# A change to a kernel

A Trainium2 kernel in Tile for eight cores. Each change is traced through the code before it is run; then its result is given, and at the end why.

## The reference

~~~python
import math
import jax, jax.numpy as jnp
from jax import lax
import numpy as np
D_MODEL = 2048
BATCH = 1
SEQ = 256
DEPTH = 1
GRID_W = 64
CTX_LEN = 256
CONV_WIDTH = D_MODEL // 2
CONV_TAPS = 3
N_DIFF_HEADS = 8
DIFF_HEAD_DIM = 64
ATTN_WIDTH = N_DIFF_HEADS * 2 * DIFF_HEAD_DIM
ROPE_THETA = 10000.0
AXIS_ROT = DIFF_HEAD_DIM // 2
Q_BLOCK = 128
RMS_EPS = 1e-6
QK_SCALE = DIFF_HEAD_DIM ** -0.5
A_OFF = 0
Q_OFF = A_OFF + 4 * CONV_WIDTH
K_OFF = Q_OFF + ATTN_WIDTH
V_OFF = K_OFF + ATTN_WIDTH
ZB_OFF = V_OFF + ATTN_WIDTH
G_OFF = ZB_OFF + ATTN_WIDTH
PROJ_COLS = G_OFF + 2 * D_MODEL
kernel_name = "hybrid_shortconv_diffattn_dit_block"
def _rms(x):
    xf = x.astype(jnp.float32)
    return (xf * lax.rsqrt(jnp.mean(xf * xf, axis=-1, keepdims=True) + RMS_EPS)).astype(x.dtype)
def _axial_rope_tables(n_tokens, dtype):
    rows = n_tokens // GRID_W
    row = jnp.repeat(jnp.arange(rows, dtype=jnp.float32), GRID_W)
    col = jnp.tile(jnp.arange(GRID_W, dtype=jnp.float32), rows)
    inv_freq = ROPE_THETA ** (-jnp.arange(0, AXIS_ROT, 2, dtype=jnp.float32) / AXIS_ROT)
    ang_r = row[:, None] * inv_freq
    ang_c = col[:, None] * inv_freq
    ang = jnp.concatenate([ang_r, ang_r, ang_c, ang_c], axis=-1)
    return jnp.cos(ang).astype(dtype), jnp.sin(ang).astype(dtype)
def _rotate_half(y):
    y1, y2 = jnp.split(y, 2, axis=-1)
    return jnp.concatenate([-y2, y1], axis=-1)
def _apply_axial_rope(t, cos, sin):
    tr, tc = jnp.split(t, 2, axis=-1)
    rot = jnp.concatenate([_rotate_half(tr), _rotate_half(tc)], axis=-1)
    return t * cos[:, None, None, :] + rot * sin[:, None, None, :]
def _heads_qk(t):
    return t.reshape(t.shape[0], t.shape[1], N_DIFF_HEADS, 2, DIFF_HEAD_DIM)
def _heads_v(t):
    return t.reshape(t.shape[0], t.shape[1], N_DIFF_HEADS, 2 * DIFF_HEAD_DIM)
def _diff_softmax_mix(q, k, v, lam):
    s = jnp.einsum("bqhcd,bkhcd->bchqk", q, k).astype(jnp.float32)
    p = jax.nn.softmax(s, axis=-1)
    a = p[:, 0] - lam * p[:, 1]
    return jnp.einsum("bhqk,bkhe->bqhe", a.astype(v.dtype), v)
def _latent_diff_attention(q, k_lat, v_lat, k_ctx, v_ctx, lam):
    b, s = q.shape[0], q.shape[1]
    k = jnp.concatenate([k_lat, k_ctx], axis=1)
    v = jnp.concatenate([v_lat, v_ctx], axis=1)
    n_blk = s // Q_BLOCK
    q_blocks = q.reshape(b, n_blk, Q_BLOCK, N_DIFF_HEADS, 2, DIFF_HEAD_DIM).transpose(1, 0, 2, 3, 4, 5)
    out = lax.map(lambda qb: _diff_softmax_mix(qb, k, v, lam), q_blocks)
    return out.transpose(1, 0, 2, 3, 4).reshape(b, s, N_DIFF_HEADS, 2 * DIFF_HEAD_DIM)
def _short_conv_branch(p_a, conv_w, w_out_a):
    xa, gb, gc, za = jnp.split(p_a, 4, axis=-1)
    u = gc * xa
    up = jnp.pad(u, ((0, 0), (1, 1), (0, 0)))
    y = conv_w[0] * up[:, :-2] + conv_w[1] * up[:, 1:-1] + conv_w[2] * up[:, 2:]
    return (gb * y * jax.nn.silu(za)) @ w_out_a
def _diff_attn_out(o, zb, subln_w, lam_init, w_out_b):
    o = _rms(o) * subln_w * (1.0 - lam_init)
    o = o.reshape(o.shape[0], o.shape[1], ATTN_WIDTH)
    return (o * jax.nn.silu(zb)) @ w_out_b
def _merge(y_a, y_b, p_g, w_o):
    g_a, g_b = jnp.split(jax.nn.sigmoid(p_g), 2, axis=-1)
    return (g_a * y_a + g_b * y_b) @ w_o
def setup_float32(seed: int = 0) -> dict:
    key = jax.random.key(0)
    ks = jax.random.split(key, 14)
    f32 = jnp.float32
    x = jax.random.normal(ks[0], (BATCH, SEQ, D_MODEL), f32)
    c = jax.random.normal(ks[1], (BATCH, D_MODEL), f32)
    ctx = jax.random.normal(ks[2], (BATCH, CTX_LEN, D_MODEL), f32)
    c_ctx = jax.random.normal(ks[3], (D_MODEL,), f32)
    w_ada = jax.random.normal(ks[4], (DEPTH, D_MODEL, 3 * D_MODEL), f32) * (0.5 * D_MODEL ** -0.5)
    b_ada = jax.random.normal(ks[5], (DEPTH, 3 * D_MODEL), f32) * 0.01
    w_in = jax.random.normal(ks[6], (DEPTH, D_MODEL, PROJ_COLS), f32) * (D_MODEL ** -0.5)
    conv_w = jax.random.normal(ks[7], (DEPTH, CONV_TAPS, CONV_WIDTH), f32) * (CONV_TAPS ** -0.5)
    diff_lambda = jax.random.normal(ks[8], (DEPTH, 4, DIFF_HEAD_DIM), f32) * 0.1
    subln_w = 1.0 + 0.01 * jax.random.normal(ks[9], (DEPTH, 2 * DIFF_HEAD_DIM), f32)
    w_out_a = jax.random.normal(ks[10], (DEPTH, CONV_WIDTH, D_MODEL), f32) * (CONV_WIDTH ** -0.5)
    w_out_b = jax.random.normal(ks[11], (DEPTH, ATTN_WIDTH, D_MODEL), f32) * (ATTN_WIDTH ** -0.5)
    w_o = jax.random.normal(ks[12], (DEPTH, D_MODEL, D_MODEL), f32) * (D_MODEL ** -0.5)
    final_norm_w = 1.0 + 0.01 * jax.random.normal(ks[13], (D_MODEL,), f32)
    return {"x": x, "c": c, "ctx": ctx, "c_ctx": c_ctx, "w_ada": w_ada, "b_ada": b_ada,
            "w_in": w_in, "conv_w": conv_w, "diff_lambda": diff_lambda, "subln_w": subln_w,
            "w_out_a": w_out_a, "w_out_b": w_out_b, "w_o": w_o, "final_norm_w": final_norm_w}
def reference_float32(x, c, ctx, c_ctx, w_ada, b_ada, w_in, conv_w, diff_lambda, subln_w,
              w_out_a, w_out_b, w_o, final_norm_w):
    cos, sin = _axial_rope_tables(x.shape[1], x.dtype)
    for l in range(DEPTH):
        lam_init = 0.8 - 0.6 * math.exp(-0.3 * l)
        dl = diff_lambda[l].astype(jnp.float32)
        lam = jnp.exp(jnp.sum(dl[0] * dl[1])) - jnp.exp(jnp.sum(dl[2] * dl[3])) + lam_init
        shift, scale, gate = jnp.split(jax.nn.silu(c) @ w_ada[l] + b_ada[l], 3, axis=-1)
        c_shift, c_scale, c_gate = jnp.split(jax.nn.silu(c_ctx) @ w_ada[l] + b_ada[l], 3, axis=-1)
        h = _rms(x) * (1.0 + scale[:, None]) + shift[:, None]
        hc = _rms(ctx) * (1.0 + c_scale) + c_shift
        if l + 1 < DEPTH:
            pc = hc @ w_in[l]
            q_c = _heads_qk(pc[..., Q_OFF:K_OFF]) * QK_SCALE
            k_c = _heads_qk(pc[..., K_OFF:V_OFF])
            v_c = _heads_v(pc[..., V_OFF:ZB_OFF])
            o_c = _diff_softmax_mix(q_c, k_c, v_c, lam)
            y_ac = _short_conv_branch(pc[..., A_OFF:Q_OFF], conv_w[l], w_out_a[l])
            y_bc = _diff_attn_out(o_c, pc[..., ZB_OFF:G_OFF], subln_w[l], lam_init, w_out_b[l])
            ctx_next = ctx + c_gate * _merge(y_ac, y_bc, pc[..., G_OFF:], w_o[l])
        else:
            pkv = hc @ w_in[l][:, K_OFF:ZB_OFF]
            k_c = _heads_qk(pkv[..., :ATTN_WIDTH])
            v_c = _heads_v(pkv[..., ATTN_WIDTH:])
            ctx_next = ctx
        p = h @ w_in[l]
        q = _apply_axial_rope(_heads_qk(p[..., Q_OFF:K_OFF]), cos, sin) * QK_SCALE
        k = _apply_axial_rope(_heads_qk(p[..., K_OFF:V_OFF]), cos, sin)
        v = _heads_v(p[..., V_OFF:ZB_OFF])
        o = _latent_diff_attention(q, k, v, k_c, v_c, lam)
        y_a = _short_conv_branch(p[..., A_OFF:Q_OFF], conv_w[l], w_out_a[l])
        y_b = _diff_attn_out(o, p[..., ZB_OFF:G_OFF], subln_w[l], lam_init, w_out_b[l])
        x = x + gate[:, None] * _merge(y_a, y_b, p[..., G_OFF:], w_o[l])
        ctx = ctx_next
    return _rms(x) * final_norm_w
_drawn_inputs = setup_float32
def setup_float32(seed=0):
    import zlib
    import numpy as np
    out = dict(_drawn_inputs(seed))
    spreads = {}
    factors = {'b_ada': 7.352, 'diff_lambda': 8.0, 'subln_w': 8.0, 'final_norm_w': 5.563}
    for name, (base, spread) in spreads.items():
        noise = np.random.default_rng([zlib.crc32(name.encode()), seed]).standard_normal(out[name].shape)
        drawn = base * np.exp(spread * noise) if base else spread * noise
        out[name] = __import__('jax').numpy.asarray(drawn.astype(out[name].dtype))
    for name, factor in factors.items():
        out[name] = (out[name] * factor).astype(out[name].dtype)
    return out
def setup_inputs():
    return {k: jnp.asarray(v).astype(jnp.bfloat16) for k, v in setup_float32(0).items()}
def reference(**inputs):
    out = reference_float32(**{k: v.astype(jnp.float32) for k, v in inputs.items()})
    return jax.tree.map(lambda v: v.astype(jnp.bfloat16), out)
~~~

## The kernel

This version passes the check below. Lines that stand in the diff are not repeated here, as marked.

~~~python
import math
# ... lines 2 to 7 stand in the diff
T = 256
CW = 1024
Q_OFF = 4096
K_OFF = 5120
V_OFF = 6144
ZB_OFF = 7168
G_OFF = 8192
# ... lines 15 to 20 stand in the diff
    rows = T // 64
    row = np.repeat(np.arange(rows, dtype=np.float32), 64)
    col = np.tile(np.arange(64, dtype=np.float32), rows)
    inv = (10000.0 ** (-np.arange(0, 32, 2, dtype=np.float32) / 32)).astype(np.float32)
    ar, ac = row[:, None] * inv, col[:, None] * inv
    ang = np.concatenate([ar, ar, ac, ac], axis=-1)
    cos, sin = np.cos(ang).T, np.sin(ang).T
    cos = np.concatenate([cos, cos], 0)
    sin = np.concatenate([sin, sin], 0)
    rot = np.zeros((P, P), np.float32)
    for m in range(P):
        base, j = m // 32 * 32, m % 32
        if j < 16:
# ... lines 34 to 51 stand in the diff
        tc.psum_pool(name="pss", bufs=1) as pss,
# ... lines 53 to 126 stand in the diff
        ub_e = tl("ub_e", [P, 8, T])
        m_m = [tl(f"m_m{i}", [P, T]) for i in range(2)]
        m_e = [tl(f"m_e{i}", [P, 8, T]) for i in range(2)]
        z_m = [tl(f"z_m{i}", [P, 256]) for i in range(2)]
# ... lines 131 to 282 stand in the diff
                o1 = tl(f"o1{qt}", [P, 128], f32)
# ... lines 284 to 347 stand in the diff
~~~

## The check

Each version is built for the chip and then run in the instruction-level simulator with its race detector on. The run must end, and the outputs must be finite and agree with the reference within bounds. A version can fail by a data race, a semaphore race, a deadlock, NaN or inf, wrong values, a read of memory that it has not written, or a refusal by the build. The simulator fills memory that was never written with NaN and refuses most reads of bytes that still belong to an earlier tile. Tile gives a tile its slot at its first write; tiles of one tag take their slots in the order in which the code first writes them, while other ready work may be reordered; a deadlock over slots is found when the kernel is built.

## Change 1, to the kernel above

~~~diff
--- before.py
+++ after.py
@@ -2,6 +2,8 @@
 import numpy as np
 import concourse.bass as bass
 from concourse import mybir
+from concourse.kernels.custom_comms.operand import DstId, remote_transfer
+from concourse.libnrt import PhysicalAddress, get_dma_mask_from_physical, logical_to_physical_core_id
 P = 128
 D = 2048
 KT = 16
@@ -15,6 +17,8 @@
 EPS = 1e-6
 LAM_INIT = 0.8 - 0.6 * math.exp(0.0)
 QK = 64 ** -0.5
+LAG = 4
+WARM0, WARM1, WARM2 = 6, 6, 6
 def input_shard_spec():
     return {}
 def _tables():
@@ -34,18 +38,33 @@
             rot[base + j + 16, m] = -1.0
         else:
             rot[base + j - 16, m] = 1.0
-    return np.concatenate([cos, sin, rot, np.eye(P, dtype=np.float32)], 1).astype(mybir.dt.np(mybir.dt.bfloat16))
+    cos, sin, ones = cos, sin, np.ones((P, P), np.float32)
+    return np.concatenate([cos, sin, rot, np.eye(P, dtype=np.float32), ones], 1).astype(mybir.dt.np(mybir.dt.bfloat16))
+def _block_sum():
+    k = np.arange(P)
+    return (k[:, None] % 32 == k[None, :] % 32).astype(np.float32)
+def _peers(arm):
+    node = arm.node_id_4 & 1
+    base = arm.logical - arm.logical % 8
+    return [logical_to_physical_core_id(base + r, node) for r in range(8)], arm.logical % 8
+def _engines(src, dst, n, taken=0):
+    free = get_dma_mask_from_physical(src, dst) & ~taken
+    mine = [e for e in range(15, -1, -1) if free >> e & 1][:n]
+    assert len(mine) == n
+    return sum(1 << e for e in mine)
 def kernel(tc, ins, outs):
     nc = tc.nc
-    bf, f32 = mybir.dt.bfloat16, mybir.dt.float32
+    bf, f32, i32 = mybir.dt.bfloat16, mybir.dt.float32, mybir.dt.int32
     A = mybir.AluOpType
     F = mybir.ActivationFunctionType
+    E = mybir.EngineType
     X = mybir.AxisListType.X
     out = outs[0]
     w_in, w_ada, w_o = ins["w_in"][0], ins["w_ada"][0], ins["w_o"][0]
     w_oa, w_ob = ins["w_out_a"][0], ins["w_out_b"][0]
-    V, S, G, SY = nc.vector, nc.scalar, nc.gpsimd, nc.sync
+    V, S, G, SY, TE = nc.vector, nc.scalar, nc.gpsimd, nc.sync, nc.tensor
     table = nc.inline_tensor(_tables(), name="rope_tab")
+    table32 = nc.inline_tensor(_block_sum(), name="blk_tab")
     with (
         tc.sbuf_pool(name="sb", bufs=1) as sb,
         tc.psum_pool(name="pmm", bufs=4) as pmm,
@@ -53,74 +72,96 @@
         tc.psum_pool(name="ptr", bufs=2) as ptr,
     ):
         pid = SY.partition_id()
+        pid_s = S.partition_id()
         def tl(name, shape, dt=bf, tag=None):
             return sb.tile(shape, dt, name=name, tag=tag or name)
         def mm_tile():
             return pmm.tile([P, 512], f32, name="mm")
-        i32 = mybir.dt.int32
-        def rsqrt(t):
-            shape = list(t.shape)
-            y = sb.tile(shape, f32, name="rsq_y", bufs=2)
-            a = sb.tile(shape, f32, name="rsq_a", bufs=2)
-            V.tensor_scalar(y[:].bitcast(i32), t[:].bitcast(i32), 1, None, A.logical_shift_right)
-            V.tensor_scalar(y[:].bitcast(i32), y[:].bitcast(i32), -1.0, float(0x5F3759DF), A.mult, A.add)
-            for it in range(3):
-                V.tensor_tensor(a[:], y[:], y[:], A.mult)
-                V.tensor_tensor(a[:], a[:], t[:], A.mult)
-                V.tensor_scalar(a[:], a[:], -0.5, 1.5, A.mult, A.add)
-                V.tensor_tensor(t[:] if it == 2 else y[:], y[:], a[:], A.mult)
+        def tr_tile():
+            return ptr.tile([P, 1024], bf, name="tr")
+        def rsqrt16(m, name):
+            a = tl(name + "_a", [P, 1], f32)
+            y = tl(name + "_y", [P, 1], f32)
+            V.tensor_scalar(y[:].bitcast(i32), m.bitcast(i32), -0.5, float(0x5F3759DF), A.mult, A.add)
+            V.scalar_tensor_tensor(a[:], y[:], m, y[:], A.mult, A.mult)
+            V.tensor_scalar(y[:], a[:], -3.0, y[:], A.add, A.mult)
+            V.scalar_tensor_tensor(a[:], y[:], m, y[:], A.mult, A.mult)
+            V.tensor_scalar(y[:], a[:], -12.0, y[:], A.add, A.mult)
+            return y
+        bulk = []
+        def load(dst, src):
+            ins_ = SY.dma_start(out=dst, in_=src)
+            if len(bulk) >= LAG:
+                tc.add_manual_dep(ins_.ins, bulk[-LAG].ins.name,
+                                  mybir.DependencyInfo(mybir.DependencyClass.Sync, mybir.DependencyReason.DATA),
+                                  reason="bounded DMA queue")
+            bulk.append(ins_)
+            return ins_
+        xs = tl("xs", [P, 512])
+        cs = tl("cs", [P, 512])
         cin = tl("cin", [P, 2, KT])
         S.dma_start(out=cin[:, 0], in_=ins["c"][0].rearrange("(p k) -> p k", p=P))
         S.dma_start(out=cin[:, 1], in_=ins["c_ctx"][:].rearrange("(p k) -> p k", p=P))
-        tab = tl("tab", [P, 768])
+        for c in range(4):
+            SY.dma_start(out=xs[32 * c:32 * c + 32], in_=ins["x"][0, bass.ds(pid * 32, 32), c * 512:(c + 1) * 512])
+        tab = tl("tab", [P, 896])
+        blk = tl("blk", [P, P], f32)
         S.dma_start(out=tab[:], in_=table[:, :])
-        cosT, sinT, rot, ident = tab[:, 0:256], tab[:, 256:512], tab[:, 512:640], tab[:, 640:768]
+        S.dma_start(out=blk[:], in_=table32[:, :])
+        cosT, sinT, rot, ident, onesq = tab[:, 0:256], tab[:, 256:512], tab[:, 512:640], tab[:, 640:768], tab[:, 768:896]
+        ones = onesq[0:1, :]
         row = tl("row", [1, 256 + 128 + 256 + 768])
         dl_r, sub_r, fw_r, b_r = row[:, 0:256], row[:, 256:384], row[:, 384:640], row[:, 640:1408]
+        S.dma_start(out=b_r.rearrange("o (s c) -> o s c", s=3),
+                    in_=ins["b_ada"][:].rearrange("o (s c) -> o s c", s=3)[:, :, bass.ds(pid_s * 256, 256)])
+        for c in range(4):
+            S.dma_start(out=cs[32 * c:32 * c + 32], in_=ins["ctx"][0, bass.ds(pid_s * 32, 32), c * 512:(c + 1) * 512])
         S.dma_start(out=dl_r, in_=ins["diff_lambda"].rearrange("l a b -> l (a b)"))
         S.dma_start(out=sub_r, in_=ins["subln_w"][:, :])
-        xs = tl("xs", [64, D], tag="b2")
-        SY.dma_start(out=xs[0:32], in_=ins["x"][0, bass.ds(pid * 32, 32), :])
-        SY.dma_start(out=xs[32:64], in_=ins["ctx"][0, bass.ds(pid * 32, 32), :])
-        wada = tl("wada", [P, KT, 768])
+        S.dma_start(out=fw_r, in_=ins["final_norm_w"][:].unsqueeze(0)[:, bass.ds(pid_s * 256, 256)])
+        cw = tl("cw", [3, P])
+        S.dma_start(out=cw[:], in_=ins["conv_w"][0][:, bass.ds(pid_s * 128, 128)])
+        wada = tl("wada", [P, 3, KT, 256])
         wav = w_ada.rearrange("(p k) c -> p k c", p=P)
-        for s, off in ((0, 2048), (1, 0)):
-            for h in range(2):
-                SY.dma_start(out=wada[:, 8 * h:8 * h + 8, s * 256:(s + 1) * 256],
-                             in_=wav[:, 8 * h:8 * h + 8, bass.ds(pid * 256 + off, 256)])
-        for s, off in ((0, 2048), (1, 0), (2, 4096)):
-            SY.dma_start(out=b_r[:, s * 256:(s + 1) * 256], in_=ins["b_ada"][:, bass.ds(pid * 256 + off, 256)])
-        SY.dma_start(out=fw_r, in_=ins["final_norm_w"][:].unsqueeze(0)[:, bass.ds(pid * 256, 256)])
-        cw = tl("cw", [3, P])
-        SY.dma_start(out=cw[:], in_=ins["conv_w"][0][:, bass.ds(pid * 128, 128)])
+        def load_ada(s):
+            off = (2048, 0, 4096)[s]
+            for q in range(4):
+                load(wada[:, s, 4 * q:4 * q + 4], wav[:, 4 * q:4 * q + 4, bass.ds(pid * 256 + off, 256)])
+        load_ada(0)
+        load_ada(1)
         wiv = w_in.rearrange("(k p) c -> p k c", p=P)
-        names = ["q", "k", "v", "gc", "xa", "za", "gb", "zb"]
-        offs = dict(q=Q_OFF, k=K_OFF, v=V_OFF, zb=ZB_OFF, xa=0, gb=1024, gc=2048, za=3072)
-        wsec = {}
-        for n in names:
-            wsec[n] = tl("w_" + n, [P, KT, 128])
-            for h in range(2):
-                SY.dma_start(out=wsec[n][:, 8 * h:8 * h + 8], in_=wiv[:, 8 * h:8 * h + 8, bass.ds(pid * 128 + offs[n], 128)])
+        par, pair = pid & 1, pid >> 1
+        sec_off = [(Q_OFF, ZB_OFF), (K_OFF, V_OFF), (0, 1024), (2048, 3072)]
+        wsec = []
+        for i, (e, o) in enumerate(sec_off):
+            w = tl(f"w_s{i}", [P, KT, 256])
+            for q in range(4):
+                load(w[:, 4 * q:4 * q + 4], wiv[:, 4 * q:4 * q + 4, bass.ds(pair * 256 + par * (o - e) + e, 256)])
+            wsec.append(w)
         wg = tl("wg", [P, 2, KT, 256])
         for s in range(2):
-            for h in range(4):
-                SY.dma_start(out=wg[:, s, 4 * h:4 * h + 4], in_=wiv[:, 4 * h:4 * h + 4, bass.ds(pid * 256 + G_OFF + s * D, 256)])
+            for q in range(4):
+                load(wg[:, s, 4 * q:4 * q + 4], wiv[:, 4 * q:4 * q + 4, bass.ds(pid * 256 + G_OFF + s * D, 256)])
+        load_ada(2)
+        wo = tl("wo", [P, KT, 256])
+        for q in range(4):
+            load(wo[:, 4 * q:4 * q + 4], w_o.rearrange("(k p) c -> p k c", p=P)[:, 4 * q:4 * q + 4, bass.ds(pid * 256, 256)])
         wout = tl("wout", [P, 2, 8, 256])
         for s, w in ((0, w_oa), (1, w_ob)):
-            SY.dma_start(out=wout[:, s], in_=w.rearrange("(k p) c -> p k c", p=P)[:, :, bass.ds(pid * 256, 256)])
-        for h in range(2):
-            SY.dma_start(out=wada[:, 8 * h:8 * h + 8, 512:768], in_=wav[:, 8 * h:8 * h + 8, bass.ds(pid * 256 + 4096, 256)])
-        wo = tl("wo", [P, KT, 256])
-        for h in range(2):
-            SY.dma_start(out=wo[:, 8 * h:8 * h + 8], in_=w_o.rearrange("(k p) c -> p k c", p=P)[:, 8 * h:8 * h + 8, bass.ds(pid * 256, 256)])
+            for q in range(2):
+                load(wout[:, s, 4 * q:4 * q + 4], w.rearrange("(k p) c -> p k c", p=P)[:, 4 * q:4 * q + 4, bass.ds(pid * 256, 256)])
         xres = tl("xres", [P, 2, 256])
-        SY.dma_start(out=xres[:], in_=ins["x"][0].rearrange("(t p) c -> p t c", p=P)[:, :, bass.ds(pid * 256, 256)])
+        load(xres[:], ins["x"][0].rearrange("(t p) c -> p t c", p=P)[:, :, bass.ds(pid * 256, 256)])
         mod_m = tl("mod_m", [P, 8], f32)
         mod_e = tl("mod_e", [P, 8, 8], f32)
-        xn_m = tl("xn_m", [P, KT, 32])
-        xn_e = tl("xn_e", [P, 8, KT * 32])
+        xn_m = [tl(f"xn_m{i}", [P, 8, 32]) for i in range(2)]
+        xn_e = [tl(f"xn_e{i}", [P, 8, 256]) for i in range(2)]
         cn_m = tl("cn_m", [P, KT, 32])
         cn_e = tl("cn_e", [P, 8, KT * 32])
+        e1 = tl("e1", [P, 2, 768])
+        e2 = tl("e2", [P, 2, 512])
+        d1 = tl("d1", [P, 2, 768])
+        d2 = tl("d2", [P, 2, 512])
         ua_m = tl("ua_m", [P, T])
         ua_e = tl("ua_e", [P, 8, T])
         ub_m = tl("ub_m", [P, T])
@@ -131,152 +172,193 @@
         z_e = [tl(f"z_e{i}", [P, 8, 256]) for i in range(2)]
         s_m = [tl(f"s_m{i}", [P, 1], f32) for i in range(2)]
         s_e = [tl(f"s_e{i}", [P, 8, 1], f32) for i in range(2)]
-        shared = [*s_e, mod_e, xn_e, cn_e, ua_e, ub_e, *m_e, *z_e]
-        ones = tl("ones", [1, 128])
-        V.memset(ones[:], 1.0)
-        with tc.collective(replica_groups=[list(range(8))], shared_outs=[t[:] for t in shared], sems=11) as cc:
+        shared = [mod_e, *xn_e, cn_e, d1, d2, ua_e, ub_e, *m_e, *z_e, *s_e]
+        for t in z_e:
+            G.memset(t[:], 0.0)
+        with (
+            tc.collective(replica_groups=[list(range(8))], shared_outs=[t[:] for t in shared], sems=14) as cc,
+            tc.manual_schedule(engines={E.PE}),
+        ):
             sems = iter(cc.sems)
             def gather(dst, src):
                 s = next(sems)
                 inc = cc.remote_dma_broadcast_einops(dst, src, remote_sem=s, repeat="R p f -> S p R f")
                 cc.wait_inc(s, inc, acquire=[dst])
-            sq = tl("sq", [64, D], tag="b0")
-            ss = tl("ss", [64, 2], f32)
-            S.activation(sq[:, 0:1024], xs[:, 0:1024], F.Square, accum_out=ss[:, 0:1])
-            V.scalar_tensor_tensor(sq[:, 1024:], xs[:, 1024:], 1.0, xs[:, 1024:], A.mult, A.mult, accum_out=ss[:, 1:2])
-            rs = tl("rs", [64, 1], f32)
-            V.tensor_tensor(rs[:], ss[:, 0:1], ss[:, 1:2], A.add)
-            V.tensor_scalar(rs[:], rs[:], 1.0 / D, EPS, A.mult, A.add)
-            rsqrt(rs)
-            xn = tl("xn", [64, D], tag="b1")
-            V.tensor_scalar(xn[:], xs[:], rs[:], None, A.mult)
-            for h in range(2):
-                pt = ptr.tile([P, 1024], bf, name="tr")
-                for i in range(8):
-                    ko = h * 8 + i
-                    nc.tensor.transpose(pt[:, i * 64:(i + 1) * 64], xn[:, ko * 128:(ko + 1) * 128], ident[0:64, 0:64])
-                pv = pt[:, 0:512].rearrange("p (k t) -> p k t", t=64)
-                V.tensor_copy(xn_m[:, 8 * h:8 * h + 8, :], pv[:, :, 0:32])
-                S.copy(cn_m[:, 8 * h:8 * h + 8, :], pv[:, :, 32:64])
-            gather(xn_e[:], xn_m[:].rearrange("p k t -> p (k t)"))
-            gather(cn_e[:], cn_m[:].rearrange("p k t -> p (k t)"))
+            def pair_swap(dst, src):
+                s = next(sems)
+                for arm in tc.SwitchCoreId([E.Pool], n=256):
+                    phys, me = _peers(arm)
+                    taken, transfers = 0, []
+                    for t in range(2):
+                        to = phys[me - me % 2 + t]
+                        mask = _engines(arm.pa.phys, to, 8, taken)
+                        taken |= mask
+                        pa = PhysicalAddress.from_phys(to)
+                        transfers.append(remote_transfer(dst_ids=[DstId(rid=arm.pa.rid, pnc=pa.pnc)], dma_engine_mask=mask,
+                                                         remote_sem=s.sem, src=src[:, t], dst=dst[:, me % 2]))
+                    cc.remote_dma_fused(transfers)
+                cc.wait_inc(s, 16, acquire=[dst[:]])
+            def to_rank0(dst, src):
+                s = next(sems)
+                for arm in tc.SwitchCoreId([E.Pool], n=256):
+                    phys, me = _peers(arm)
+                    mask = _engines(arm.pa.phys, phys[0], 8)
+                    cc.remote_dma(dst[:, me], src[:], remote_sem=s, pid=PhysicalAddress.from_phys(phys[0]).pnc,
+                                  routing_id=arm.pa.rid, dma_engine_mask=mask)
+                    if me == 0:
+                        cc.wait_inc(s, 64, acquire=[dst[:]])
+            def own_rows(src, name, outs_):
+                sq = tl(name + "_sq", [P, 512])
+                ss = tl(name + "_ss", [P, 2], f32)
+                S.activation(sq[:], src[:], F.Square, accum_out=ss[:, 0:1])
+                p = mm_tile()
+                TE.matmul(p[:, 0:1], blk[:], ss[:, 0:1], start=True, stop=True)
+                V.tensor_scalar(ss[:, 1:2], p[:, 0:1], 1.0 / D, EPS, A.mult, A.add)
+                y = rsqrt16(ss[:, 1:2], name)
+                n = tl(name + "_n", [P, 512])
+                V.tensor_scalar(n[:], src[:], y[:], 1.0 / 16, A.mult, A.mult)
+                pt = tr_tile()
+                for j in range(4):
+                    TE.transpose(pt[:, j * 128:(j + 1) * 128], n[:, j * 128:(j + 1) * 128], ident)
+                pv = pt[:, 0:512].rearrange("p (j c t) -> p c j t", j=4, c=4)
+                return pv
             th = tl("th_c", [P, 2, KT], f32)
             S.activation(th[:], cin[:], F.Tanh, scale=0.5)
             sc_f = tl("sc_f", [P, 2, KT], f32)
             V.scalar_tensor_tensor(sc_f[:], th[:], 1.0, cin[:], A.add, A.mult)
             sc = tl("sc", [P, KT, 2])
             V.tensor_scalar(sc[:].rearrange("p k c -> p c k"), sc_f[:], 0.5, None, A.mult)
+            def warm(n):
+                p = mm_tile()
+                for i in range(n):
+                    TE.matmul(p[:, 0:256], ident, tab[:, 0:256], start=True, stop=True)
+            warm(WARM0)
+            pv = own_rows(xs, "xo", None)
+            for i in range(2):
+                V.tensor_copy(xn_m[i][:].rearrange("p (c j) t -> p c j t", c=2), pv[:, 2 * i:2 * i + 2])
+                gather(xn_e[i][:], xn_m[i][:].rearrange("p k t -> p (k t)"))
+            warm(WARM1)
             pa = mm_tile()
-            for s in range(2):
+            def ada_cols(p, s, cols):
                 for t in range(2):
-                    o = pa[:, (s * 2 + t) * 2:(s * 2 + t) * 2 + 2]
-                    nc.tensor.matmul(o, b_r[:, s * 256 + t * 128:s * 256 + t * 128 + 128], ones[:, 0:2], start=True, stop=False)
+                    o = p[:, (s * 2 + t) * 2:(s * 2 + t) * 2 + 2]
+                    TE.matmul(o, b_r[:, s * 256 + t * 128:s * 256 + t * 128 + 128], ones[:, 0:2], start=True, stop=False)
                     for k in range(KT):
-                        nc.tensor.matmul(o, wada[:, k, s * 256 + t * 128:s * 256 + t * 128 + 128], sc[:, k, :], start=False, stop=(k == KT - 1))
+                        TE.matmul(o, wada[:, s, k, t * 128:t * 128 + 128], sc[:, k, :], start=False, stop=(k == KT - 1))
+            ada_cols(pa, 0, None)
             V.tensor_scalar(mod_m[:, 0:4], pa[:, 0:4], 1.0, None, A.add)
+            warm(WARM2)
+            cv = own_rows(cs, "co", None)
+            S.copy(cn_m[:].rearrange("p (c j) t -> p c j t", c=4), cv)
+            ada_cols(pa, 1, None)
             V.tensor_copy(mod_m[:, 4:8], pa[:, 4:8])
             gather(mod_e[:], mod_m[:])
+            gather(cn_e[:], cn_m[:].rearrange("p k t -> p (k t)"))
             h = [tl(f"h{k}", [P, 512]) for k in range(KT)]
-            for w, src in ((0, xn_e), (1, cn_e)):
-                for k in range(KT):
-                    r, t = k // 2, k % 2
-                    V.tensor_scalar(h[k][:, w * 256:(w + 1) * 256].rearrange("p (r t) -> p r t", r=8),
-                                    src[:, :, k * 32:(k + 1) * 32],
-                                    mod_e[:, r, t * 2 + w:t * 2 + w + 1], mod_e[:, r, 4 + t * 2 + w:4 + t * 2 + w + 1],
-                                    A.mult, A.add)
+            def modulate(k, w, src):
+                r, t = k // 2, k % 2
+                V.tensor_scalar(h[k][:, w * 256:(w + 1) * 256].rearrange("p (r t) -> p r t", r=8), src,
+                                mod_e[:, r, t * 2 + w:t * 2 + w + 1], mod_e[:, r, 4 + t * 2 + w:4 + t * 2 + w + 1],
+                                A.mult, A.add)
+            for k in range(KT):
+                modulate(k, 0, xn_e[k // 8][:, :, k % 8 * 32:(k % 8 + 1) * 32])
+            for k in range(KT):
+                modulate(k, 1, cn_e[:, :, k * 32:(k + 1) * 32])
             pc = mm_tile()
-            nc.tensor.matmul(pc[:, 0:3], cw[:], ident[0:3, 0:3], start=True, stop=True)
-            nc.tensor.matmul(pc[:, 4:5], sub_r, ones[:, 0:1], start=True, stop=True)
+            TE.matmul(pc[:, 0:3], cw[:], ident[0:3, 0:3], start=True, stop=True)
+            TE.matmul(pc[:, 4:5], sub_r, ones[:, 0:1], start=True, stop=True)
             cst = tl("cst", [P, 8], f32)
             V.tensor_copy(cst[:, 0:3], pc[:, 0:3])
             V.tensor_scalar(cst[:, 4:5], pc[:, 4:5], 0.5 * (1.0 - LAM_INIT), None, A.mult)
             pl = mm_tile()
-            nc.tensor.matmul(pl[:, 0:256], ones[:], dl_r, start=True, stop=True)
+            TE.matmul(pl[:, 0:256], ones, dl_r, start=True, stop=True)
+            TE.matmul(pl[:, 256:512], ones, fw_r, start=True, stop=True)
             dl = tl("dl", [P, 256], f32)
-            V.tensor_copy(dl[:], pl[:, 0:256])
+            S.copy(dl[:], pl[:, 0:256])
+            fw = tl("fw", [P, 256], f32)
+            S.copy(fw[:], pl[:, 256:512])
             dls = tl("dls", [P, 4], f32)
             dlj = tl("dlj", [P, 64], f32)
             V.scalar_tensor_tensor(dlj[:], dl[:, 0:64], 1.0, dl[:, 64:128], A.mult, A.mult, accum_out=dls[:, 0:1])
             V.scalar_tensor_tensor(dlj[:], dl[:, 128:192], 1.0, dl[:, 192:256], A.mult, A.mult, accum_out=dls[:, 1:2])
             S.activation(dls[:, 2:4], dls[:, 0:2], F.Exp)
             lam = tl("lam", [P, 1], f32)
-            V.tensor_tensor(lam[:], dls[:, 2:3], dls[:, 3:4], A.subtract)
-            V.tensor_scalar(lam[:], lam[:], LAM_INIT, None, A.add)
-            pf = mm_tile()
-            nc.tensor.matmul(pf[:, 0:256], ones[:], fw_r, start=True, stop=True)
-            fw = tl("fw", [P, 256], f32)
-            S.copy(fw[:], pf[:, 0:256])
-            def project(n, width):
+            V.tensor_scalar(lam[:], dls[:, 2:3], dls[:, 3:4], LAM_INIT, A.subtract, A.add)
+            def project(i, t, width):
                 p = mm_tile()
                 for k in range(KT):
-                    nc.tensor.matmul(p[:, 0:width], wsec[n][:, k], h[k][:, 0:width], start=(k == 0), stop=(k == KT - 1))
+                    TE.matmul(p[:, 0:width], wsec[i][:, k, t * 128:(t + 1) * 128], h[k][:, 0:width], start=(k == 0), stop=(k == KT - 1))
                 return p
+            for t in range(2):
+                p = project(0, t, 256)
+                S.copy(e1[:, t, 0:256], p[:, 0:256])
+            for t in range(2):
+                p = project(1, t, 512)
+                S.copy(e1[:, t, 256:768], p[:])
+            pair_swap(d1, e1)
+            for t in range(2):
+                p = project(2, t, 256)
+                S.copy(e2[:, t, 0:256], p[:, 0:256])
+            q_r, k_r, zb, vT = d1[:, 0, 0:256], d1[:, 0, 256:768], d1[:, 1, 0:256], d1[:, 1, 256:768]
             qk = {}
-            for n, width in (("q", 256), ("k", 512)):
-                p = project(n, width)
-                raw = tl(n + "_raw", [P, 512])
-                S.copy(raw[:, 0:width], p[:, 0:width])
+            for n, src in (("q", q_r), ("k", k_r)):
                 pr = mm_tile()
-                nc.tensor.matmul(pr[:, 0:256], rot, raw[:, 0:256], start=True, stop=True)
-                t1 = tl(n + "_t1", [P, 256], f32)
-                t2 = tl(n + "_t2", [P, 256], f32)
-                V.tensor_tensor(t1[:], raw[:, 0:256], cosT, A.mult)
+                TE.matmul(pr[:, 0:256], rot, src[:, 0:256], start=True, stop=True)
+                t1 = tl(n + "_t1", [P, 256])
+                t2 = tl(n + "_t2", [P, 256])
+                o = tl(n + "_o", [P, 256])
+                V.tensor_tensor(t1[:], src[:, 0:256], cosT, A.mult)
                 V.tensor_tensor(t2[:], pr[:, 0:256], sinT, A.mult)
-                V.tensor_tensor(raw[:, 0:256], t1[:], t2[:], A.add)
-                qk[n] = raw
-            p = project("v", 512)
-            vT = tl("vT", [P, 512])
-            S.copy(vT[:], p[:])
-            pt = ptr.tile([P, 1024], bf, name="tr")
+                V.tensor_tensor(o[:], t1[:], t2[:], A.add)
+                qk[n] = o
+            pt = tr_tile()
             for i in range(4):
-                nc.tensor.transpose(pt[:, i * 128:(i + 1) * 128], vT[:, i * 128:(i + 1) * 128], ident)
+                TE.transpose(pt[:, i * 128:(i + 1) * 128], vT[:, i * 128:(i + 1) * 128], ident)
             vv = tl("vv", [P, 4, 128])
-            V.tensor_copy(vv[:].rearrange("p a b -> p (a b)"), pt[:, 0:512])
-            p = project("gc", 256)
-            gc_s = tl("gc_s", [P, 256])
-            S.copy(gc_s[:], p[:, 0:256])
-            p = project("xa", 256)
-            u = tl("u", [P, 258])
-            V.memset(u[:, 0:1], 0.0)
-            V.memset(u[:, 257:258], 0.0)
-            V.tensor_tensor(u[:, 1:257], p[:, 0:256], gc_s[:], A.mult)
-            cy = tl("cy", [P, 256], f32)
-            V.tensor_scalar(cy[:], u[:, 0:256], cst[:, 0:1], None, A.mult)
-            V.scalar_tensor_tensor(cy[:], u[:, 1:257], cst[:, 1:2], cy[:], A.mult, A.add)
-            V.scalar_tensor_tensor(cy[:], u[:, 2:258], cst[:, 2:3], cy[:], A.mult, A.add)
-            p = project("za", 256)
-            tza = tl("tza", [P, 256])
-            sza = tl("sza", [P, 256], f32)
-            S.activation(tza[:], p[:, 0:256], F.Tanh, scale=0.5)
-            V.scalar_tensor_tensor(sza[:], tza[:], 1.0, p[:, 0:256], A.add, A.mult)
-            V.tensor_tensor(cy[:], cy[:], sza[:], A.mult)
-            p = project("gb", 256)
-            V.scalar_tensor_tensor(ua_m[:], p[:, 0:256], 0.5, cy[:], A.mult, A.mult)
-            gather(ua_e[:], ua_m[:])
-            p = project("zb", 256)
+            S.copy(vv[:].rearrange("p a b -> p (a b)"), pt[:, 0:512])
             tzb = tl("tzb", [P, 256])
-            szb = tl("szb", [P, 256], f32)
-            S.activation(tzb[:], p[:, 0:256], F.Tanh, scale=0.5)
-            V.scalar_tensor_tensor(szb[:], tzb[:], 1.0, p[:, 0:256], A.add, A.mult)
-            for qt in range(2):
+            szb = tl("szb", [P, 256])
+            S.activation(tzb[:], zb, F.Tanh, scale=0.5)
+            V.scalar_tensor_tensor(szb[:], tzb[:], 1.0, zb, A.add, A.mult)
+            for t in range(2):
+                p = project(3, t, 256)
+                S.copy(e2[:, t, 256:512], p[:, 0:256])
+            pair_swap(d2, e2)
+            def gate_proj(s, ct):
+                p = mm_tile()
+                for k in range(KT):
+                    TE.matmul(p[:, 0:256], wg[:, s, k, ct * 128:(ct + 1) * 128], h[k][:, 0:256], start=(k == 0), stop=(k == KT - 1))
+                g = tl(f"tg{s}{ct}", [P, 256])
+                S.activation(g[:], p[:, 0:256], F.Tanh, scale=0.5)
+                return g
+            def scores(qt):
                 st = pss.tile([P, 2, 512], f32, name="st")
                 for c in range(2):
-                    nc.tensor.matmul(st[:, c], qk["q"][c * 64:(c + 1) * 64, qt * 128:(qt + 1) * 128], qk["k"][c * 64:(c + 1) * 64, :], start=True, stop=True)
+                    lo, hi = c * 64, (c + 1) * 64
+                    qs = qk["q"][lo:hi, qt * 128:(qt + 1) * 128]
+                    TE.matmul(st[:, c, 0:256], qs, qk["k"][lo:hi, :], start=True, stop=True)
+                    TE.matmul(st[:, c, 256:512], qs, k_r[lo:hi, 256:512], start=True, stop=True)
                 nm = tl(f"nm{qt}", [P, 2], f32)
                 V.tensor_reduce(nm[:], st[:], X, A.max, negate=True)
                 V.tensor_scalar(nm[:], nm[:], QK, None, A.mult)
                 pr_ = tl(f"pr{qt}", [P, 2, 512])
                 sm = tl(f"sm{qt}", [P, 2], f32)
-                po = mm_tile()
                 for c in range(2):
                     S.activation(pr_[:, c], st[:, c], F.Exp, bias=nm[:, c:c + 1], scale=QK, accum_out=sm[:, c:c + 1])
-                    pt = ptr.tile([P, 1024], bf, name="tr")
+                return pr_, sm
+            def mix(qt, pr_, sm):
+                po = mm_tile()
+                pTs = []
+                for c in range(2):
+                    pt = tr_tile()
                     for i in range(4):
-                        nc.tensor.transpose(pt[:, i * 128:(i + 1) * 128], pr_[:, c, i * 128:(i + 1) * 128], ident)
+                        TE.transpose(pt[:, i * 128:(i + 1) * 128], pr_[:, c, i * 128:(i + 1) * 128], ident)
                     pT = tl(f"pT{qt}{c}", [P, 512])
                     V.tensor_copy(pT[:], pt[:, 0:512])
+                    pTs.append(pT)
+                for c in range(2):
                     for i in range(4):
-                        nc.tensor.matmul(po[:, c * 128:(c + 1) * 128], pT[:, i * 128:(i + 1) * 128], vv[:, i], start=(i == 0), stop=(i == 3))
+                        TE.matmul(po[:, c * 128:(c + 1) * 128], pTs[c][:, i * 128:(i + 1) * 128], vv[:, i], start=(i == 0), stop=(i == 3))
                 rc = tl(f"rc{qt}", [P, 2], f32)
                 V.reciprocal(rc[:], sm[:])
                 V.tensor_tensor(rc[:, 1:2], rc[:, 1:2], lam[:], A.mult)
@@ -284,64 +366,103 @@
                 V.tensor_scalar(o1[:], po[:, 128:256], rc[:, 1:2], None, A.mult)
                 o0 = tl(f"o0{qt}", [P, 128], f32)
                 V.scalar_tensor_tensor(o0[:], po[:, 0:128], rc[:, 0:1], o1[:], A.mult, A.subtract)
-                so = tl(f"so{qt}", [P, 1], f32)
-                V.scalar_tensor_tensor(o1[:], o0[:], 1.0, o0[:], A.mult, A.mult, accum_out=so[:])
-                V.tensor_scalar(so[:], so[:], 1.0 / 128, EPS, A.mult, A.add)
-                rsqrt(so)
+                so = tl(f"so{qt}", [P, 2], f32)
+                V.scalar_tensor_tensor(o1[:], o0[:], 1.0, o0[:], A.mult, A.mult, accum_out=so[:, 0:1])
+                V.tensor_scalar(so[:, 1:2], so[:, 0:1], 1.0 / 128, EPS, A.mult, A.add)
+                y = rsqrt16(so[:, 1:2], f"so{qt}")
                 on = tl(f"on{qt}", [P, 128])
-                V.tensor_scalar(on[:], o0[:], so[:], None, A.mult)
-                pt = ptr.tile([P, 1024], bf, name="tr")
-                nc.tensor.transpose(pt[:, 0:128], on[:], ident)
+                V.tensor_scalar(on[:], o0[:], y[:], 1.0 / 16, A.mult, A.mult)
+                return on
+            def ub(qt, on):
+                pt = tr_tile()
+                TE.transpose(pt[:, 0:128], on[:], ident)
                 V.scalar_tensor_tensor(ub_m[:, qt * 128:(qt + 1) * 128], pt[:, 0:128], cst[:, 4:5], szb[:, qt * 128:(qt + 1) * 128], A.mult, A.mult)
+            tg = {}
+            a0 = scores(0)
+            tg[0, 0] = gate_proj(0, 0)
+            a1 = scores(1)
+            on0 = mix(0, *a0)
+            tg[1, 0] = gate_proj(1, 0)
+            on1 = mix(1, *a1)
+            xa, gc, gb, za = d2[:, 0, 0:256], d2[:, 0, 256:512], d2[:, 1, 0:256], d2[:, 1, 256:512]
+            u = tl("u", [P, 258])
+            V.memset(u[:, 0:1], 0.0)
+            V.memset(u[:, 257:258], 0.0)
+            V.tensor_tensor(u[:, 1:257], xa, gc, A.mult)
+            cy = tl("cy", [P, 256], f32)
+            V.tensor_scalar(cy[:], u[:, 0:256], cst[:, 0:1], None, A.mult)
+            V.scalar_tensor_tensor(cy[:], u[:, 1:257], cst[:, 1:2], cy[:], A.mult, A.add)
+            V.scalar_tensor_tensor(cy[:], u[:, 2:258], cst[:, 2:3], cy[:], A.mult, A.add)
+            tza = tl("tza", [P, 256])
+            sza = tl("sza", [P, 256])
+            S.activation(tza[:], za, F.Tanh, scale=0.5)
+            V.scalar_tensor_tensor(sza[:], tza[:], 1.0, za, A.add, A.mult)
+            V.scalar_tensor_tensor(sza[:], sza[:], 0.5, gb, A.mult, A.mult)
+            V.tensor_tensor(ua_m[:], cy[:], sza[:], A.mult)
+            gather(ua_e[:], ua_m[:])
+            tg[0, 1] = gate_proj(0, 1)
+            ub(0, on0)
+            ub(1, on1)
             gather(ub_e[:], ub_m[:])
-            tg = {}
+            tg[1, 1] = gate_proj(1, 1)
+            pgc = mm_tile()
+            for t in range(2):
+                TE.matmul(pgc[:, t:t + 1], b_r[:, 512 + t * 128:640 + t * 128], ones[:, 0:1], start=True, stop=False)
+                for k in range(KT):
+                    TE.matmul(pgc[:, t:t + 1], wada[:, 2, k, t * 128:t * 128 + 128], sc[:, k, 0:1], start=False, stop=(k == KT - 1))
+            gcol = tl("gcol", [P, 2], f32)
+            V.tensor_scalar(gcol[:], pgc[:, 0:2], 0.5, None, A.mult)
+            pgb = mm_tile()
+            for t in range(2):
+                hi = tl(f"g_hi{t}", [P, P])
+                lo = tl(f"g_lo{t}", [P, P])
+                V.tensor_scalar(hi[:], ident, gcol[:, t:t + 1], None, A.mult)
+                V.scalar_tensor_tensor(lo[:], ident, gcol[:, t:t + 1], hi[:], A.mult, A.subtract)
+                TE.matmul(pgb[:, t * 128:(t + 1) * 128], onesq, hi[:], start=True, stop=False)
+                TE.matmul(pgb[:, t * 128:(t + 1) * 128], onesq, lo[:], start=False, stop=True)
+            gate = tl("gate", [P, 256])
+            V.tensor_copy(gate[:], pgb[:, 0:256])
+            for q in range(4):
+                V.tensor_tensor(wo[:, 4 * q:4 * q + 4], wo[:, 4 * q:4 * q + 4],
+                                gate[:].unsqueeze(1).broadcast_to([P, 4, 256]), A.mult)
+            def out_proj(s, ct, e):
+                p = mm_tile()
+                for k in range(8):
+                    TE.matmul(p[:, 0:256], wout[:, s, k, ct * 128:(ct + 1) * 128], e[:, k], start=(k == 0), stop=(k == 7))
+                return p
+            ma = []
             for ct in range(2):
-                for s in range(2):
-                    p = mm_tile()
-                    for k in range(KT):
-                        nc.tensor.matmul(p[:, 0:256], wg[:, s, k, ct * 128:(ct + 1) * 128], h[k][:, 0:256], start=(k == 0), stop=(k == KT - 1))
-                    g = tl(f"tg{s}{ct}", [P, 256])
-                    S.activation(g[:], p[:, 0:256], F.Tanh, scale=0.5)
-                    tg[s, ct] = g
-            scb = tl("scb", [P, KT, 128], tag="b2")
-            V.tensor_copy(scb[:], sc[:, :, 0:1].broadcast_to([P, KT, 128]))
-            pg = mm_tile()
-            nc.tensor.matmul(pg[:, 0:256], ones[:], b_r[:, 512:768], start=True, stop=False)
-            for k in range(KT):
-                nc.tensor.matmul(pg[:, 0:256], scb[:, k], wada[:, k, 512:768], start=False, stop=(k == KT - 1))
-            gate = tl("gate", [P, 256], f32)
-            V.tensor_scalar(gate[:], pg[:, 0:256], 0.5, None, A.mult)
+                ya = out_proj(0, ct, ua_e)
+                m = tl(f"ma{ct}", [P, 256], f32)
+                V.scalar_tensor_tensor(m[:], tg[0, ct][:], 1.0, ya[:, 0:256], A.add, A.mult)
+                ma.append(m)
             for ct in range(2):
-                ya, yb = mm_tile(), mm_tile()
-                for s, (pp, e) in enumerate(((ya, ua_e), (yb, ub_e))):
-                    for k in range(8):
-                        nc.tensor.matmul(pp[:, 0:256], wout[:, s, k, ct * 128:(ct + 1) * 128], e[:, k], start=(k == 0), stop=(k == 7))
-                ma = tl(f"ma{ct}", [P, 256], f32)
+                yb = out_proj(1, ct, ub_e)
                 mb = tl(f"mb{ct}", [P, 256], f32)
-                V.scalar_tensor_tensor(ma[:], tg[0, ct][:], 1.0, ya[:, 0:256], A.add, A.mult)
                 V.scalar_tensor_tensor(mb[:], tg[1, ct][:], 1.0, yb[:, 0:256], A.add, A.mult)
-                V.tensor_tensor(m_m[ct][:], ma[:], mb[:], A.add)
+                V.tensor_tensor(m_m[ct][:], ma[ct][:], mb[:], A.add)
                 gather(m_e[ct][:], m_m[ct][:])
             zp = [mm_tile(), mm_tile()]
+            for tt in range(2):
+                TE.matmul(zp[tt][:, 0:256], ident, xres[:, tt], start=True, stop=False)
             for ct in range(2):
                 for tt in range(2):
                     for r in range(8):
-                        nc.tensor.matmul(zp[tt][:, 0:256], m_e[ct][:, r, tt * 128:(tt + 1) * 128], wo[:, 2 * r + ct],
-                                         start=(ct == 0 and r == 0), stop=(ct == 1 and r == 7))
+                        TE.matmul(zp[tt][:, 0:256], m_e[ct][:, r, tt * 128:(tt + 1) * 128], wo[:, 2 * r + ct],
+                                  start=False, stop=(ct == 1 and r == 7))
             for tt in range(2):
-                z = tl(f"z{tt}", [P, 256], f32)
-                V.tensor_tensor(z[:], zp[tt][:, 0:256], gate[:], A.mult)
-                V.tensor_tensor(z[:], z[:], xres[:, tt], A.add)
                 zj = tl(f"zj{tt}", [P, 256], f32)
-                S.activation(zj[:], z[:], F.Square, accum_out=s_m[tt][:])
+                S.activation(zj[:], zp[tt][:, 0:256], F.Square, accum_out=s_m[tt][:])
+                V.tensor_tensor(z_m[tt][:], zp[tt][:, 0:256], fw[:], A.mult)
                 gather(s_e[tt][:], s_m[tt][:])
-                V.tensor_tensor(z_m[tt][:, 0:256], z[:], fw[:], A.mult)
-                gather(z_e[tt][:], z_m[tt][:])
+                to_rank0(z_e[tt], z_m[tt])
             for tt in range(2):
-                zs = tl(f"zs{tt}", [P, 1], f32)
-                V.tensor_reduce(zs[:], s_e[tt][:].rearrange("p r o -> p (r o)"), X, A.add)
-                V.tensor_scalar(zs[:], zs[:], 1.0 / D, EPS, A.mult, A.add)
-                rsqrt(zs)
-                fo = tl(f"fo{tt}", [P, 8, 256], tag=f"b{tt}")
-                V.tensor_scalar(fo[:], z_e[tt][:, :, 0:256], zs[:], None, A.mult)
-                SY.dma_start(out=out[0, tt * 128:(tt + 1) * 128, :], in_=fo[:].rearrange("p r c -> p (r c)"))
+                zs = tl(f"zs{tt}", [P, 2], f32)
+                V.tensor_reduce(zs[:, 0:1], s_e[tt][:].rearrange("p r o -> p (r o)"), X, A.add)
+                V.tensor_scalar(zs[:, 1:2], zs[:, 0:1], 1.0 / D, EPS, A.mult, A.add)
+                y = rsqrt16(zs[:, 1:2], f"zs{tt}")
+                fo = tl(f"fo{tt}", [P, 8, 256], tag=f"w_s{tt}")
+                for hh in range(2):
+                    V.tensor_scalar(fo[:, 4 * hh:4 * hh + 4], z_e[tt][:, 4 * hh:4 * hh + 4], y[:], 1.0 / 16, A.mult, A.mult)
+                    SY.dma_start(out=out[0, tt * 128:(tt + 1) * 128, hh * 1024:(hh + 1) * 1024],
+                                 in_=fo[:, 4 * hh:4 * hh + 4].rearrange("p r c -> p (r c)"))
~~~

### Trace

1. Hunks in order.
- Imports, `LAG`, `WARM*`; the table gains a ones block (896 columns); `_block_sum`, `_peers`, `_engines` are new.
- Loads: `rsqrt16` replaces `rsqrt`; `load` chains DMAs by manual deps; `xs`, `cs` are [128,512]; `b_r` is one DMA; `wada` is [P,3,KT,256]; `wsec` holds four paired sections; `xn_m`/`xn_e` are split; `e1,e2,d1,d2` are new.
- Collective: `sems=14`, `G.memset` of `z_e`, PE under `manual_schedule`, `pair_swap`, `to_rank0`, `own_rows`, `warm`, `ada_cols`, rope, `scores`, `mix`.
- Tail: conv moved, gate folded into `wo`, residual through the PE, `fo` on tag `w_s{tt}`, output in halves.

2. Semaphore count. Gathers: xn 2, mod 1, cn 1, ua 1, ub 1, m 2, s 2 = 10. `pair_swap` takes 2, `to_rank0` 2. Total 14, equal to `sems=14`.
In `pair_swap` each core receives one transfer from itself and one from its partner, 8 engines each: 16, matching `wait_inc(s, 16)`. In `to_rank0`, 8 senders × 8 engines = 64, matching `wait_inc(s, 64)`. The increment per engine of the remote calls is not printed.

3. `rsqrt16`. The seed is y0 ≈ m^-1/2. a = y0²m; y = (a−3)·y0 = −2·y1. Then a = 4·y1²m; y = (a−12)(−2·y1) = 8·y1(3 − y1²m) = 16·y2. Every caller multiplies by `1.0 / 16`. The seed's fp32 rounding of the integer touches only low mantissa bits. Two Newton steps leave an error near 1e-5, well below bf16.

4. `own_rows`. Partition 32c+t of `xs` holds token t, columns c·512 onward. `blk` sums partitions equal mod 32, giving the full row sum. After transpose j, `pt[f, j*128+32c+t]` is feature c·512+j·128+f, so k = 4c+j. `xn_m[i]` index (c j) with c=2 gives k = 8i + local; `modulate` reads `xn_e[k // 8]` at `k % 8 * 32`. For k=13: i=1, local 5, c=3, j=1, and 4·3+1=13. Consistent; `cn_m` uses c=4 directly.

5. Pair layout. For pid=3: pair 1, par 1, section 0 loads columns 256+ZB_OFF onward, zb for heads 2 and 3. `src[:, t]` goes to core 2+t at `dst[:, 1]`. Core 2 loads q for heads 2, 3 and lands in `dst[:, 0]`. So `d1[:, 0]` = q, k and `d1[:, 1]` = zb, v of the own head. Likewise `d2[:, 0]` = xa, gc and `d2[:, 1]` = gb, za, as unpacked. All of `e1` (0:256, 256:768) and `e2` (0:256, 256:512) is written before its swap.

6. Order of the adaLN bias. The reference splits `shift, scale, gate` at columns 0, 2048, 4096. `load_ada` uses `off = (2048, 0, 4096)[s]`, so `wada[:, 0]` is scale and `wada[:, 1]` is shift. The old bias loop used the same pairs `((0, 2048), (1, 0), (2, 4096))`. The new DMA views `b_ada` as `"o (s c) -> o s c", s=3`, with c = 2048, and copies s to s. Thus `b_r[:, 0:256]` = b_ada[0 + pid·256 …], the shift bias, and `b_r[:, 256:512]` = b_ada[2048 + pid·256 …], the scale bias.
Does `ada_cols` undo the swap? It reads `b_r[:, s * 256 + t * 128:...]` with `wada[:, s, k, ...]`, the same s. For s=0, t=0, pid=0: bias b_ada[0:128] (shift) is added to weights from columns 2048:2176 (scale), and `mod_m[:, 0:4]` = that + 1. For s=1 the scale bias joins the shift weights. Nothing swaps them back.
Size: b_ada has deviation 0.01·7.352 ≈ 0.074; the difference of two entries about 0.104. h gains an error 0.104·xn + 0.104 per feature, about 0.15 against a magnitude near 1.1, so above 10 %, in both x and ctx tokens. It feeds every projection. Finite and wrong. The gate slice `b_r[:, 512 + ...]` is column 4096 onward, correct.

7. `pa` reuse. `ada_cols(pa, 0)` runs two groups in sequence in one bank, columns 0:2 and 2:4; `ada_cols(pa, 1)` later writes 4:8. The Trainium skill, "PSUM — Partial Sum Buffer", states that a first matmul clears written-bits but not data, so closed groups keep their values. Between the two calls, `warm(WARM2)` and `own_rows` take two more `mm` slots; with `pa` that is three of four. No slot cycle.

8. `mm` slots in PE program order. Warm tiles have no readers and free after their matmuls. In the attention part at most `po` and a gate tile live together; `st` has one slot, and `scores(1)` waits on the Exp reads of `scores(0)`, which need no later PE work. `ya`/`yb` are read at once; `zp` holds two. Pools are unchanged at 4+2+2 banks.

9. `scores` places row tiles c=0 and c=1 in `st[:, 0]` and `st[:, 1]`, 2 KiB each, separate banks. The two matmuls of one c use the same rows and disjoint columns, each a closed group. Context keys come unrotated from `k_r[lo:hi, 256:512]`, as the reference wants.

10. Gate and residual. `gcol` is 0.5·gate per partition; diag(hi)+diag(lo) summed by `onesq` broadcasts it along rows; `wo` columns are scaled before the `zp` matmuls read them. `zp[tt]` starts with `ident` × `xres`, then accumulates with `start=False`, one bank per tile. ScalarE and VectorE both read `zp[tt]`, one tracked tile.

11. `z_e` on cores other than rank 0 holds the zeros of `G.memset`, so its read is of written bytes. Is the memset on rank 0 ordered before the remote writes? It precedes `tc.collective`, which lists `z_e` in `shared_outs`; the entry handshake is not printed. Whether only rank 0's `out` is compared is not printed either; if not, zeros are also wrong values.

12. SBUF per partition in KiB: wada 24, wsec 32, wg 16, wo 8, wout 8, h 16, xn_e 8, cn_e 8, e/d 10, ua_e+ub_e 8, m_e 8, z_e 8, pr 4, pT 4, tab and row about 5: 167, plus about 30 of small tiles, less than 208 by more than 5. `fo` (4 KiB) reuses the 8 KiB slot of `w_s{tt}` after its last projection.

13. Weighing. Possible but unshown: a build refusal over the new remote calls or `manual_schedule`, or a race on `z_e`. Certain on every schedule: the swapped shift and scale biases of step 6, finite and far beyond bf16 rounding. The forecast is a run that ends with wrong values.

Verdict before the run: it gives wrong values (chance of passing: 5 in 100).

### Result

The version gave wrong values.

~~~text
AssertionError: relative error 2.733079e-01 > 2e-2
assert 0.27330790815264905 < 0.02
~~~

## Trying a fix

Step 6 found this fault: `b_r` holds shift, scale, gate while `wada[:, 0]` is scale and `wada[:, 1]` shift. The swapped biases explain a finite relative error of 2.733079e-01 against 2e-2. A repair must pair each bias with its own weights; the gate slice must stay.

~~~diff
--- before.py
+++ after.py
@@ -243,5 +243,5 @@
                 for t in range(2):
                     o = p[:, (s * 2 + t) * 2:(s * 2 + t) * 2 + 2]
-                    TE.matmul(o, b_r[:, s * 256 + t * 128:s * 256 + t * 128 + 128], ones[:, 0:2], start=True, stop=False)
+                    TE.matmul(o, b_r[:, (1 - s) * 256 + t * 128:(1 - s) * 256 + t * 128 + 128], ones[:, 0:2], start=True, stop=False)
                     for k in range(KT):
                         TE.matmul(o, wada[:, s, k, t * 128:t * 128 + 128], sc[:, k, :], start=False, stop=(k == KT - 1))
~~~

For s=0 the bias now comes from `b_r[:, 256:512]`, the scale bias, and for s=1 from `b_r[:, 0:256]`, the shift bias. Both lie inside the row already loaded by one DMA, so no transfer, tile or count changes. The run ended with finite values, so only a second numeric fault could remain; the recount of head layout, normalisation and gate shows none. Chance of passing: 92 in 100.

The patched version passed the check.

The run confirms that pairing `b_r[:, (1 - s) * 256 + ...]` with `wada[:, s, ...]` removes the wrong values; the patched version was not run on a chip. The patch cures the fault and gives up nothing: the single `b_ada` DMA stays and no order is added. Swapping sections 0 and 1 where `b_r` is loaded would be another place to mend, at the cost of that single DMA's plain view.

## Why change 1 failed

A bias and the weights it is added to must come from the same columns of the source. A strided view such as `"o (s c) -> o s c", s=3` keeps the order of its source, while a list of offsets can permute it. Before the change the bias loop carried the same offsets as the weight loads, so one index served both. A chip executes the same indexing and would give the same wrong values (not run).

The trace in hindsight. The forecast was right. Step 6 decided it, by the true cause. Steps 2 and 11 rested on behaviour of the tools and the check that is not printed: the remote increments per engine, the collective's entry ordering against `G.memset` of `z_e`, and which core's `out` is compared. Step 12's "about 30 of small tiles" was a low estimate: the printed small tiles add to about 35 KiB, and the total of about 202 still fits under 208. The patched version differs only in the bias slice, so it keeps all the lines these steps concern; in the simulator the doubts of step 13, a build refusal or a race on `z_e`, and the zeros on other cores did not fail the check. That settles nothing about the chip.

To carry over. When several slice loads with permuted offsets are merged into one strided DMA, the destination takes the source's order; check each reader's index against the order of the operand it is paired with, here bias section against weight section.
